# A change to a kernel

A Trainium2 kernel in raw Bass. Each change is traced through the code before it is run; then its result is given, and at the end why.

## The inputs

From the reference program:

~~~python
D_MODEL = 1024
BATCH = 1
SEQ = 256
DEPTH = 2
N_EVEN = (DEPTH + 1) // 2
N_ODD = DEPTH // 2
DN_ALPHA = (2.0 * DEPTH) ** 0.25
DN_BETA = (8.0 * DEPTH) ** -0.25
LN_EPS = 1e-5
NEG = -1e30
Q_BLOCK = 128
GM_WIDTH = D_MODEL // 2
GM_GROUPS = 4
GM_GROUP_DIM = GM_WIDTH // GM_GROUPS
GM_CHUNK = 128
MLA_HEADS = 8
MLA_NOPE = 64
MLA_ROPE = 32
MLA_V = 64
MLA_Q_RANK = D_MODEL // 4
MLA_KV_RANK = D_MODEL // 8
ROPE_BASE = 10000.0
AB_IN = 2 * GM_WIDTH + MLA_Q_RANK + MLA_KV_RANK + MLA_ROPE
AB_MIX = GM_WIDTH + MLA_HEADS * MLA_V
AB_SPLITS = (GM_WIDTH, 2 * GM_WIDTH, 2 * GM_WIDTH + MLA_Q_RANK,
             2 * GM_WIDTH + MLA_Q_RANK + MLA_KV_RANK)
NSA_HEADS = 16
NSA_GROUPS = 2
NSA_HPG = NSA_HEADS // NSA_GROUPS
NSA_DH = 64
NSA_CMP_LEN = 32
NSA_CMP_STRIDE = 16
NSA_CMP_HIDDEN = 256
NSA_SEL_LEN = 64
NSA_TOPK = 8
NSA_SEL_QBLOCK = 64
NSA_WINDOW = 512
NSA_BRANCHES = 3
NSA_KV = NSA_GROUPS * NSA_DH
C_MIX = NSA_HEADS * NSA_DH
NSA_FORCE = 1e4
MOE_GROUPS = 4
TOP_K = 2
def setup_inputs(seed=0):
    out = dict(first_inputs(seed))
    for name, value in second_inputs(seed + 1).items():
        if name != "x":
            out[name + "_2"] = value
    return out
def setup_inputs(seed=0):
    import zlib
    import numpy as np
    out = dict(_drawn_inputs(seed))
    spreads = {}
    factors = {'ab_gm_ln_b': 3.218,
     'ab_mla_q_norm': 4.335,
     'c_gate_b': 2.726,
     'mlstm_b_i_2': 45.608,
     'mlstm_norm_w_2': 3.019,
     'norm_xattn_w_2': 8.0,
     'norm_mem_w_2': 3.113,
     'norm_final_w_2': 8.411}
    for name, (base, spread) in spreads.items():
        noise = np.random.default_rng([zlib.crc32(name.encode()), seed]).standard_normal(out[name].shape)
        drawn = base * np.exp(spread * noise) if base else spread * noise
        out[name] = __import__('jax').numpy.asarray(drawn.astype(out[name].dtype))
    for name, factor in factors.items():
        out[name] = (out[name] * factor).astype(out[name].dtype)
    return out
~~~

## The kernel

This version passes the check below. Parts that the changes do not touch are left out, as marked.

~~~python
import math
from contextlib import ExitStack
import numpy as np
import concourse.bass as bass
from concourse import mybir
F32 = mybir.dt.float32
F32R = mybir.dt.float32r
I32 = mybir.dt.int32
U32 = mybir.dt.uint32
ALU = mybir.AluOpType
ACT = mybir.ActivationFunctionType
AX_X = mybir.AxisListType.X
P = 128
TOK = 256
TT = TOK // P
D = 1024
KD = D // P
SLOT = 2048
# ... lines 19 to 36 left out
class WeightRing:
    def __init__(self, core):
        self.nc = core.nc
        self.buf, self.lows = core.sb_twice("weight_ring", [P, RING, SLOT])
        self.spare, self.highs = core.sb_twice("weights_high", [P, HIGHS, SLOT])
# ... lines 42 to 48 left out
    def view(self, n, kt, cols):
        return self.buf[:, n % RING, 0:kt * cols].rearrange("p (k n) -> p k n", k=kt)
    def low(self, n, kt, cols):
        return self.lows[:, n % RING, 0:kt * cols].rearrange("p (k n) -> p k n", k=kt)
    def high(self, s, kt, cols):
        return self.highs[:, s % HIGHS, 0:kt * cols].rearrange("p (k n) -> p k n", k=kt)
    def next(self, src, split=False):
        kt, cols = src.shape[1], src.shape[2]
        n = self.tiles
        self.plan.append(("tile", n, self.view(n, kt, cols)[0:src.shape[0]], src))
# ... lines 59 to 62 left out
        return Tile(self, n, kt, cols, (self.full[n % RING], self.loaded[n % RING]), len(self.split_tiles) - 1 if split else None)
    def take(self, pe, src):
        tile = self.next(src)
        pe.wait_ge(*tile.landed)
        return tile.whole
class Tile:
    def __init__(self, ring, n, kt, cols, landed, s):
        self.ring, self.n, self.landed, self.s = ring, n, landed, s
        self.split_by = set()
        self.whole = ring.view(n, kt, cols)
        if s is not None:
            self.high, self.low = ring.high(s, kt, cols), ring.low(n, kt, cols)
    def round_high(self, act):
# ... lines 76 to 78 left out
        self.ring.nc.scalar.activation(self.high, self.whole, ACT.Copy).then_inc(self.ring.high_ready, 1)
    def leave_low(self, dve):
        dve.wait_ge(self.ring.high_ready, self.s + 1)
        self.ring.nc.vector.tensor_tensor(self.low, self.whole, self.high.bitcast(F32), ALU.subtract).then_inc(self.ring.split_ready, 1)
# ... lines 83 to 94 left out
class Core:
# ... lines 96 to 106 left out
    def sb_twice(self, name, shape, ctx=None):
        with self.nc.sbuf_tensor(name + "_rounded", shape, F32R) as rounded:
            pass
        whole = self.sb(name, shape, F32, ctx)
        return whole, rounded
    def new_sem(self, name):
        return self.ctx.enter_context(self.nc.semaphore(name))
# ... lines 114 to 206 left out
def transpose_stage(c, groups, join=True, before=None):
# ... lines 208 to 210 left out
    high = c.sig("turned_high")
# ... lines 212 to 222 left out
    def copies(eng, name, copy):
        for g, (ins, dst, who) in enumerate(groups):
            w = ins[0].shape[1]
            src = c.psum[0:w, g % 8, 0:len(ins) * P]
            if who == "both":
                split_copy(c, name, eng, dst, src.rearrange("p (a b) -> p a b", a=dst[0].shape[1]), turned.at(g + 1), high, copied[who])
# ... lines 229 to 242 left out
def split_copy(c, name, eng, dst, src, ready, high, done):
    hi, lo = dst
    if name == "act":
        eng.wait_ge(*ready)
        c.nc.scalar.activation(hi, src, ACT.Copy).then_inc(*high.up())
    else:
        done_now = done.up()
        eng.wait_ge(high.sem, high.base + done.count - done.base)
# ... lines 251 to 262 left out
def norm_stage(c, items, join=True, done=None):
# ... lines 264 to 267 left out
    def _(dve):
        for j, it in enumerate(items):
            n, w = it["src"].shape[1:]
            m = stats[:, j]
            for i in range(n):
                s = it["src"][:, i, :]
                if it["kind"] == "ln":
                    parts = max(1, w // 512)
                    for h in range(parts):
                        last = nc.vector.bn_stats(c.bn[:, i, h, :], s[:, h * (w // parts):(h + 1) * (w // parts)])
                    dve.drain()
                    nc.vector.bn_aggr(m[:, i, :], c.bn[:, i, 0:parts, :].rearrange("p a b -> p (a b)"))
# ... lines 280 to 353 left out
def rms_columns(c, parts, join=True):
    nc = c.nc
    turned, high, done = c.sig("rms_turned"), c.sig("rms_high"), c.sig("rms_split")
    groups = [(j, y, dst, k, t) for j, y, dst in parts for k in (0, 4) for t in range(TT)]
# ... lines 358 to 366 left out
    def copies(eng, which, copy):
        for g, (j, y, dst, k0, t) in enumerate(groups):
            at = lambda d: d[:, k0:k0 + 4, t * P:(t + 1) * P]
            result = c.psum[:, bank(g), :].rearrange("p (k t) -> p k t", k=4)
            if isinstance(dst, tuple):
                split_copy(c, ("act", "dve")[which], eng, tuple(at(d) for d in dst), result, turned.at(g + 1), high, done)
# ... lines 373 to 383 left out
class Job:
# ... lines 385 to 388 left out
    def claim(self, c):
# ... lines 390 to 393 left out
        self.per = next(x for x in (8, 4, 2, 1) if x <= self.kt and x * self.width <= SLOT)
        self.tiles = [c.ring.next(src[:, k:k + self.per], self.split) for k in range(0, self.kt, self.per)]
        self.ready = (c.ring.used, self.tiles[-1].n + 1)
class Rows(Job):
    def multiply(self, c, pe, pair):
        for i, tile in enumerate(self.tiles):
            tile.wait(pe)
            for t in range(TT):
                ts = slice(t * P, (t + 1) * P)
                out = c.psum[:, 2 * pair + t, 0:self.width]
                for k in range(self.per):
                    g = i * self.per + k
                    start, stop = g == 0, g == self.kt - 1
                    if self.split:
                        last = three_products(c.nc, out, [x[:, g, ts] for x in self.xT],
                                              (tile.high[:, k, :], tile.low[:, k, :]), start, stop)
                    else:
                        last = c.nc.tensor.matmul(out, self.xT[:, g, ts], tile.whole[:, k, :], start=start, stop=stop)
# ... lines 412 to 414 left out
class Cols(Job):
    def multiply(self, c, pe, pair):
        tile, = self.tiles
        tile.wait(pe)
        for m in range(self.width // P):
            ms = slice(m * P, (m + 1) * P)
            out = c.psum[:, 2 * pair, m * TOK:(m + 1) * TOK]
            for k in range(self.kt):
                start, stop = k == 0, k == self.kt - 1
                if self.split:
                    last = three_products(c.nc, out, (tile.high[:, k, ms], tile.low[:, k, ms]),
                                          [x[:, k, :] for x in self.xT], start, stop)
                else:
                    last = c.nc.tensor.matmul(out, tile.whole[:, k, ms], self.xT[:, k, :], start=start, stop=stop)
# ... lines 429 to 617 left out
MLA_H, MLA_NOPE, MLA_ROPE, MLA_V = 8, 64, 32, 64
MLA_QK = MLA_NOPE + MLA_ROPE
MLA_QR, MLA_KVR = 256, 128
# ... lines 621 to 655 left out
def ab_mixer(c, cat, ctx, ahead):
    nc, arg = c.nc, c.arg
# ... lines 658 to 660 left out
    low = sb("low", [P, TT, MLA_QR + MLA_KVR + MLA_ROPE])
# ... lines 662 to 681 left out
    jobs = [
        Rows(c.xs, w_in, 0, 512, "act", lambda r: nc.scalar.activation(u[:, :, :], r, ACT.Gelu_apprx_tanh)),
        Rows(c.xs, w_in, 512, 512, "act", lambda r: nc.scalar.activation(v[:, :, :], r, ACT.Gelu_apprx_tanh)),
        Rows(c.xs, w_in, 1024, 416, "dve", lambda r: nc.vector.tensor_copy(low[:, :, :], r))]
# ... lines 686 to 734 left out
    norm_stage(c, [
        dict(src=v[:, :, :], dst=v[:, :, :], kind="ln", eps=LN_EPS, gain=gm_g[:, :], bias=gm_b[:, :]),
        dict(src=low[:, :, 0:MLA_QR], dst=lown[:, :, 0:MLA_QR], kind="rms", eps=LN_EPS, gain=low_g[:, 0:MLA_QR], bias=None),
        dict(src=low[:, :, MLA_QR:MLA_QR + MLA_KVR], dst=lown[:, :, MLA_QR:], kind="rms", eps=LN_EPS,
# ... lines 739 to 770 left out
    def _(dve):
        kr = low[:, :, MLA_QR + MLA_KVR:]
# ... lines 773 to 796 left out
def nsa_mixer(c, cat, ctx, ahead):
    nc, arg = c.nc, c.arg
# ... lines 799 to 839 left out
    parts = (c.xh[:, :, :], input_lows[:, :, :].rearrange("p t (k s) -> p (t k) s", s=TOK))
    high = c.sig("input_high")
    def input_low(dve):
        dve.wait_ge(*high.at(1))
        nc.vector.tensor_tensor(parts[1], c.xT[:, :, :], c.xh[:, :, :].bitcast(F32), ALU.subtract).then_inc(*c.sig("input_split").up())
    projection(c, [
        Step("act", lambda act: nc.scalar.activation(c.xh[:, :, :], c.xT[:, :, :], ACT.Copy).then_inc(*high.up())),
# ... lines 847 to 849 left out
        Cols(parts, w_in, at(0), NSA_KV, "act", spread(0, lambda d, r: nc.scalar.activation(d, r, ACT.Copy))),
        Cols(parts, w_in, at(1), NSA_KV, "dve", spread(1, nc.vector.tensor_copy)),
        Cols(parts, w_in, at(2), NSA_KV, "act", spread(2, lambda d, r: nc.scalar.activation(d, r, ACT.Copy))),
        Cols(parts, w_in, at(4), NSA_KV, "dve", spread(3, nc.vector.tensor_copy))] + [
        Cols(parts, w_in, j * 256, 256, "dve" if j % 2 else "act",
# ... lines 855 to 917 left out
    def _(pe):
        for t in range(TT):
            for h in range(NSA_H):
                g, a = h // NSA_HPG, h % 2
                rows = slice(a * 64, a * 64 + 64)
                last = nc.tensor.matmul(c.psum[:, 2 * a + t, (h // 2) * NCMP:(h // 2 + 1) * NCMP],
                                        qT[rows, h // 2, t * P:(t + 1) * P], kc[rows, g * NCMP:(g + 1) * NCMP], start=True, stop=True)
# ... lines 925 to 998 left out
CH = 256
def claim_stream(c, n, gate, up, down):
    ring = c.ring
    p0, s0, loaded0 = ring.tiles, len(ring.split_tiles), list(ring.loaded)
# ... lines 1003 to 1007 left out
    return (p0, loaded0, s0), [Tile(ring, x, KD, CH, (ring.full[x % RING], loaded0[x % RING] + 16), s0 + x - p0)
                               for x in (p0, p0 + 1)]
def stream_ffn(c, n, start, then, ctx):
    nc, ring = c.nc, c.ring
# ... lines 1012 to 1016 left out
    p0, loaded0, s0 = start
# ... lines 1018 to 1030 left out
    def two_products(pe, j, i):
        if j >= 2:
            pe.wait_ge(hidden_ready.sem, hidden_ready.base + (j - 1) + U * i)
        for tile, bank in ((gate_tile(j), 0), (up_tile(j), 2)):
            pe.wait_ge(ring.split_ready, s0 + tile - p0 + 1 + 3 * U * i)
            high, low = ring.high(s0 + tile - p0, KD, CH), ring.low(tile, KD, CH)
            for m in range(2):
                for k in range(KD):
                    ms = slice(m * P, (m + 1) * P)
                    last = three_products(nc, c.psum[:, bank + j % 2, m * TOK:(m + 1) * TOK], (high[:, k, ms], low[:, k, ms]),
                                          [x[:, k, :] for x in c.xs], k == 0, k == KD - 1)
            last.then_inc(ring.used, 1)
    def third_product(pe, j, i):
# ... lines 1044 to 1047 left out
        pe.wait_ge(ring.split_ready, s0 + tile - p0 + 1 + 3 * U * i)
        high, low = ring.high(s0 + tile - p0, 2, D), ring.low(tile, 2, D)
        for t in range(TT):
            for h in range(2):
                for m in range(2):
                    ts, hs = slice(t * P, (t + 1) * P), slice(h * 512, (h + 1) * 512)
                    last = three_products(nc, c.psum[:, 4 + 2 * t + h, :],
                                          (hidden_high[:, j % 2, m, ts], hidden_low[:, j % 2, m, ts]),
                                          (high[:, m, hs], low[:, m, hs]), m == 0, m == 1)
# ... lines 1057 to 1069 left out
    def round_high(act, tile, i):
# ... lines 1071 to 1073 left out
        nc.scalar.activation(ring.high(s0 + tile - p0, 1, SLOT), ring.view(tile, 1, SLOT), ACT.Copy).then_inc(ring.high_ready, 1)
    def leave_low(dve, tile, i):
        dve.wait_ge(ring.high_ready, s0 + tile - p0 + 1 + 3 * U * i)
        w = ring.view(tile, 1, SLOT)
        nc.vector.tensor_tensor(ring.low(tile, 1, SLOT), w, ring.high(s0 + tile - p0, 1, SLOT).bitcast(F32), ALU.subtract).then_inc(ring.split_ready, 1)
# ... lines 1079 to 1159 left out
class SplitExpert:
    def __init__(self, c, p0, per, chunks, xg, squashed, hidden, outT, landed, used):
        self.c, self.p0, self.per, self.chunks, self.xg, self.outT = c, p0, per, chunks, xg, outT
        self.landed, self.used = landed, used
        self.s0 = len(c.ring.split_tiles)
# ... lines 1165 to 1167 left out
        parts = c.S_rounded[:, 1, :, :].rearrange("p k (a s) -> p a k s", a=2)
        self.xh, self.xl = parts[:, 0], parts[:, 1]
        flat = c.xl[:, :, :].rearrange("p k t -> p (k t)")
        self.hh, self.hl = (flat[:, a:a + 512].rearrange("p (j m s) -> p j m s", j=2, m=2) for a in (0, 512))
        self.rows = c.xT[:, :, :].rearrange("p k t -> p (k t)")[:, 1024:2048]
# ... lines 1173 to 1190 left out
    def parts(self, q, kt, cols):
        return self.c.ring.high(self.s0 + q, kt, cols), self.c.ring.low(self.p0 + q, kt, cols)
    def wait_split(self, pe, q, i):
        pe.wait_ge(self.c.ring.split_ready, 3 * self.chunks * i + (self.s0 + q + 1))
    def tensor(self, pe, i, wait_written, spare):
        c, nc, chunks = self.c, self.c.nc, self.chunks
        psum = c.psum
        def first(q, j, bank):
            self.wait_split(pe, q, i)
            high, low = self.parts(q, KD, CH)
            for k in range(KD):
                last = three_products(nc, psum[:, bank + j % 2, 0:CH], (self.xh[:, k, :], self.xl[:, k, :]),
                                      (high[:, k, :], low[:, k, :]), k == 0, k == KD - 1)
# ... lines 1204 to 1211 left out
        def third(j):
            self.wait_split(pe, self.down(j), i)
            pe.wait_ge(*self.nth(self.hidden_low, j + 1, i, chunks))
            high, low = self.parts(self.down(j), 2, D)
            for h in range(2):
                hs = slice(h * 512, (h + 1) * 512)
                for m in range(2):
                    last = three_products(nc, psum[:, 4 + h, :], (self.hh[:, j % 2, m, :], self.hl[:, j % 2, m, :]),
                                          (high[:, m, hs], low[:, m, hs]), j == 0 and m == 0, j == chunks - 1 and m == 1)
# ... lines 1221 to 1235 left out
        for k in range(KD):
# ... lines 1237 to 1240 left out
            last = nc.tensor.transpose(psum[:, 6 + k // 4, (k % 4) * P:(k % 4 + 1) * P], self.rows[:, k * P:(k + 1) * P], c.ident[:, :])
# ... lines 1242 to 1245 left out
    def high(self, act, q, i):
        ring = self.c.ring
        self.landed(act, self.p0 + q, i)
        before = q - HIGHS if q >= HIGHS else q - HIGHS + 3 * self.chunks - self.per
        act.wait_ge(ring.used, self.per * i + (self.p0 + before + 1))
        self.c.nc.scalar.activation(ring.high(self.s0 + q, 1, SLOT), ring.view(self.p0 + q, 1, SLOT), ACT.Copy).then_inc(ring.high_ready, 1)
    def low(self, dve, q, i):
        ring = self.c.ring
        dve.wait_ge(ring.high_ready, 3 * self.chunks * i + (self.s0 + q + 1))
        self.c.nc.vector.tensor_tensor(ring.low(self.p0 + q, 1, SLOT), ring.view(self.p0 + q, 1, SLOT),
                                       ring.high(self.s0 + q, 1, SLOT).bitcast(F32), ALU.subtract).then_inc(ring.split_ready, 1)
    EARLY = 2
    def order(self, split, squash, part, next_window, next_split):
        last = self.chunks - 1
# ... lines 1260 to 1287 left out
    def scalar(self, act, i, gate_squashed, next_window):
# ... lines 1289 to 1291 left out
            nc.scalar.activation(self.squashed[:, j % 2, 0, :], c.psum[:, j % 2, 0:CH], ACT.Silu).then_inc(gate_squashed.sem, 1)
        def part(j):
            act.wait_ge(*self.nth(self.turned, j + 1, i, self.chunks))
            nc.scalar.activation(self.hh[:, j % 2], self.hidden_columns(j), ACT.Copy).then_inc(self.hidden_high.sem, 1)
        self.order(lambda q: self.high(act, q, i), squash, part,
                   lambda: next_window and next_window(), lambda q: next_window and self.high(act, q, i + 1))
        act.wait_ge(*self.nth(self.half_made, 1, i, 1))
        nc.scalar.activation(self.rows[:, 0:512], c.psum[:, 4, :], ACT.Copy).then_inc(self.rows_act.sem, 1)
    def vector(self, dve, i, o, wait_squashed, hidden_ready, written, next_window):
        c, nc = self.c, self.c.nc
        def combine(j):
            self.used(dve, self.p0 + self.up(j), i)
            wait_squashed(j)
            nc.vector.tensor_tensor(self.hidden[:, j % 2, 0, :], self.squashed[:, j % 2, 0, :], c.psum[:, 2 + j % 2, 0:CH], ALU.mult).then_inc(hidden_ready.sem, 1)
        def part(j):
            dve.wait_ge(*self.nth(self.hidden_high, j + 1, i, self.chunks))
            nc.vector.tensor_tensor(self.hl[:, j % 2], self.hidden_columns(j), self.hh[:, j % 2].bitcast(F32), ALU.subtract).then_inc(self.hidden_low.sem, 1)
        self.order(lambda q: self.low(dve, q, i), combine, part,
                   lambda: next_window and next_window(), lambda q: next_window and self.low(dve, q, i + 1))
        self.used(dve, self.p0 + self.down(self.chunks - 1), i)
        nc.vector.tensor_copy(self.rows[:, 512:], c.psum[:, 5, :]).then_inc(self.rows_dve.sem, 1)
        dve.wait_ge(*self.nth(self.rows_turned, 1, i, 1))
        nc.vector.tensor_copy(self.outT[:, :, bass.ds(o, P)],
                              c.psum[:, 6:8, :].rearrange("p b (k s) -> p (b k) s", k=4)).then_inc(written.sem, 1)
    def wide_tensor(self, pe, i, xw, hidden_ready, written, full, spare):
        c, nc, chunks = self.c, self.c.nc, self.chunks
        psum, ring = c.psum, c.ring
        body = RING // 3
        assert (chunks - 2) % body == 0
        base = chunks * i + hidden_ready.base + 1
        def two(j, turn):
            pe.wait_ge(hidden_ready.sem, body * turn + (base + j))
            for q, bank in ((self.gate(j), 0), (self.up(j), 2)):
                sem, count = full(self.p0 + self.per * i + q)
                pe.wait_ge(sem, 16 * turn + count)
                wt = ring.view(self.p0 + q, KD, CH)
                for m in range(2):
                    for k in range(KD):
                        last = nc.tensor.matmul(psum[:, bank, m * TOK:(m + 1) * TOK], wt[:, k, m * P:(m + 1) * P], xw[:, k, :],
                                                start=(k == 0), stop=(k == KD - 1))
                last.then_inc(ring.used, 1)
        def third(j, turn, q):
            pe.wait_ge(hidden_ready.sem, body * turn + (base + j + 1))
            if j == 0:
                pe.wait_ge(written.sem, written.base + 1 + i)
            sem, count = full(self.p0 + self.per * i + q)
            pe.wait_ge(sem, 16 * turn + count)
            wt = ring.view(self.p0 + q, 2, D)
            for k in range(KD):
                for m in range(2):
                    last = nc.tensor.matmul(psum[:, 4 + k // 2, (k % 2) * TOK:(k % 2 + 1) * TOK], wt[:, m, k * P:(k + 1) * P],
                                            self.wide_hidden[:, m, :], start=(j == 0 and m == 0 and k % 2 == 0),
                                            stop=(j == chunks - 1 and m == 1), skip_group_check=True)
            last.then_inc(ring.used, 1 + (spare if j == chunks - 1 else 0))
        pe.wait_ge(*self.nth(self.hidden_high, chunks, i, chunks))
        pe.wait_ge(*self.nth(self.hidden_low, chunks, i, chunks))
        pe.drain().then_inc(self.turned.sem, chunks)
        pe.drain().then_inc(self.rows_turned.sem, 1)
        pe.drain().then_inc(self.half_made.sem, 1)
        two(0, 0)
        two(1, 0)
        third(0, 0, self.down(0))
        with pe.Fori(0, (chunks - 2) // body) as turn:
            for j in range(1, 1 + body):
                two(j + 1, turn)
                third(j, turn, self.down(j))
        third(chunks - 1, 0, self.down(chunks - 1))
    def wide_scalar(self, act, i, o, xw, gate_squashed, next_window):
        c, nc, chunks = self.c, self.c.nc, self.chunks
        nc.scalar.activation(xw, self.xg[:, :, bass.ds(o, TOK)], ACT.Copy).then_inc(self.hidden_high.sem, chunks)
        act.drain().then_inc(self.rows_act.sem, 1)
        act.drain().then_inc(c.ring.high_ready, 3 * chunks - self.EARLY)
        for j in range(chunks):
            self.used(act, self.p0 + self.gate(j), i)
            nc.scalar.activation(self.wide_squashed, self.halves(0), ACT.Silu).then_inc(gate_squashed.sem, 1)
        if next_window:
            self.high(act, 0, i + 1)
            next_window()
            self.high(act, 1, i + 1)
    def wide_vector(self, dve, i, o, wait_squashed, hidden_ready, written, next_window):
        c, nc, chunks = self.c, self.c.nc, self.chunks
        self.wait_split(dve, self.EARLY - 1, i)
        for q in range(self.EARLY):
            whole = c.ring.view(self.p0 + q, 1, SLOT)
            last = nc.vector.tensor_tensor(whole, whole, c.ring.high(self.s0 + q, 1, SLOT).bitcast(F32), ALU.add)
        dve.drain().then_inc(self.hidden_low.sem, chunks)
        dve.drain().then_inc(self.rows_dve.sem, 1)
        dve.drain().then_inc(c.ring.split_ready, 3 * chunks - self.EARLY)
        for j in range(chunks):
            self.used(dve, self.p0 + (self.up(j) if j == 0 else max(self.up(j), self.down(j - 1))), i)
            wait_squashed(j)
            nc.vector.tensor_tensor(self.wide_hidden, self.wide_squashed, self.halves(2), ALU.mult).then_inc(hidden_ready.sem, 1)
        self.used(dve, self.p0 + self.down(chunks - 1), i)
        nc.vector.tensor_copy(self.outT[:, :, bass.ds(o, TOK)],
                              c.psum[:, 4:8, :].rearrange("p b (m t) -> p (b m) t", m=2)).then_inc(written.sem, 1)
        if next_window:
            self.low(dve, 0, i + 1)
            next_window()
            self.low(dve, 1, i + 1)
    def halves(self, bank):
        return self.c.psum[:, bank, :].rearrange("p (m t) -> p m t", m=2)
SLOTS = 2 * TOK
def sparse_experts(c, n, chunks, unroll, narrow, rows, oh, pw, gate, up, down, outT, alpha, ctx, params=(), meanwhile=None):
    nc, ring = c.nc, c.ring
    width = SLOTS + TOK
    sb = lambda name, shape, dt=F32: c.sb("e_" + name, shape, dt, ctx)
    if outT is None:
        outT = sb("outT", [P, KD, width])
    xg = sb("xg", [P, KD, width]) if chunks > 1 else c.ring.spare[:, :, :].rearrange("p a b -> p (a b)")[:, 0:KD * width].rearrange("p (k s) -> p k s", k=KD)
    squashed, hidden = (c.spare_x[:, a:a + 4, :].rearrange("p (a b) t -> p a b t", a=2) for a in (0, 4))
    member, place, cnt = sb("member", [P, TT, n]), sb("place", [P, TT, n]), sb("cnt", [P, n])
    off, ends, prod = sb("off", [P, n]), sb("ends", [P, n]), sb("prod", [P, TT, 2, n])
    slot = sb("slot", [P, TT, 2])
    cnt_i, off_i = sb("cnt_i", [1, n], I32), sb("off_i", [1, n], I32)
    flat = outT[:, :, :].rearrange("p k s -> p (k s)")
    G = flat[:, 2048:3072].rearrange("p (t s) -> p t s", t=TT)
    GW = flat[:, 3072:4096].rearrange("p (t s) -> p t s", t=TT)
    iota_i, iota = flat[:, 4096:4608].bitcast(I32), flat[:, 4608:5120]
    part = flat[:, 5120:6144].rearrange("p (t s) -> p t s", t=TT)
    spread = c.PT[:, :, :].rearrange("p a b -> p (a b)").rearrange("p (s t) -> p s t", t=TOK)
    if params:
        load_params(c, params)
    joined, ranked, iotas, matrices = c.sig("members_ready"), c.sig("ranks_ready"), c.sig("iota_ready"), c.sig("matrices_ready")
    gathered, padded = c.sig("rows_gathered"), c.sig("gather_copied")
    @c.block.gpsimd
    def _(pool):
        nc.gpsimd.iota(iota_i, pattern=[[1, SLOTS]], base=0, channel_multiplier=0).then_inc(*iotas.up())
        nc.gpsimd.memset(xg[:, :, SLOTS:], 0.0)
    @c.block.vector
    def _(dve):
        nc.vector.tensor_tensor(member[:, :, :], oh[:, :, 0, :], oh[:, :, 1, :], ALU.add).then_inc(*joined.up())
        dve.wait_ge(*iotas.at(1))
        c.dve(nc.vector.tensor_copy(iota, iota_i))
        dve.wait_ge(*ranked.at(1))
        c.dve(nc.vector.tensor_copy(cnt[:, :], c.psum[:, 2, 0:n]))
        c.dve(nc.vector.tensor_tensor_scan(ends[:, :], c.ones[:, 0:n], cnt[:, :], 0.0, ALU.mult, ALU.add))
        c.dve(nc.vector.tensor_tensor(off[:, :], ends[:, :], cnt[:, :], ALU.subtract))
        nc.vector.tensor_copy(cnt_i[:, :], cnt[0:1, :])
        nc.vector.tensor_copy(off_i[:, :], off[0:1, :])
        for t in range(TT):
            last = nc.vector.scalar_tensor_tensor(place[:, t, :], c.psum[:, t, 0:n], -1.0, off[:, :], ALU.add, ALU.add)
        c.dve(last)
        dve.drain()
        c.dve(nc.vector.tensor_tensor(prod[:, :, :, :], oh[:, :, :, :], place[:, :, :].unsqueeze(2).broadcast_to([P, TT, 2, n]), ALU.mult))
        c.dve(nc.vector.tensor_reduce(slot[:, :, :], prod[:, :, :, :], AX_X, ALU.add))
        for t in range(TT):
            nc.vector.tensor_scalar(G[:, t, :], iota, slot[:, t, 0:1], None, ALU.is_equal)
            nc.vector.tensor_scalar(GW[:, t, :], iota, slot[:, t, 0:1], pw[:, t, 0:1], ALU.is_equal, ALU.mult)
            nc.vector.tensor_scalar(part[:, t, :], iota, slot[:, t, 1:2], pw[:, t, 1:2], ALU.is_equal, ALU.mult)
        dve.drain()
        for t in range(TT):
            nc.vector.scalar_tensor_tensor(G[:, t, :], iota, slot[:, t, 1:2], G[:, t, :], ALU.is_equal, ALU.add)
        nc.vector.tensor_tensor(GW, GW, part, ALU.add)
        dve.drain().then_inc(*matrices.up())
    @c.block.tensor
    def _(pe):
        pe.wait_ge(*joined.at(1))
        nc.tensor.matmul(c.psum[:, 0, 0:n], c.tri01[:, :], member[:, 0, :], start=True, stop=True)
        nc.tensor.matmul(c.psum[:, 1, 0:n], c.ones[:, :], member[:, 0, :], start=True, stop=False)
        nc.tensor.matmul(c.psum[:, 1, 0:n], c.tri01[:, :], member[:, 1, :], start=False, stop=True)
        for t in range(TT):
            last = nc.tensor.matmul(c.psum[:, 2, 0:n], c.ones[:, :], member[:, t, :], start=(t == 0), stop=(t == TT - 1))
        last.then_inc(*ranked.up())
        pe.wait_ge(*matrices.at(1))
        for k in range(KD):
            for t in range(TT):
                last = nc.tensor.matmul(c.psum[:, k, :], rows[:, t, k * P:(k + 1) * P], G[:, t, :], start=(t == 0), stop=(t == TT - 1))
            last.then_inc(*gathered.up())
# ... lines 1460 to 1480 left out
    p0 = ring.tiles
# ... lines 1482 to 1522 left out
    def two_products(pe, x, j, i, w):
# ... lines 1524 to 1529 left out
        for tile, bank in ((gate_tile(x, j), 0), (gate_tile(x, j) + 1, 2)):
            landed(pe, tile, i)
            wt = ring.view(tile, KD, CH)
# ... lines 1533 to 1537 left out
    def third_product(pe, x, j, i, w):
# ... lines 1539 to 1544 left out
        wt = ring.view(tile, 2, D)
# ... lines 1546 to 1616 left out
    def split_streams():
# ... lines 1618 to 1624 left out
        def _(act):
            o = offset(act, 0, 0)
            way.high(act, 0, 0)
            way.window_high(act, 0, o)
            way.high(act, 1, 0)
# ... lines 1630 to 1635 left out
        def _(dve):
# ... lines 1637 to 1640 left out
            way.low(dve, 0, 0)
            way.window_rest(dve, 0, o)
            way.low(dve, 1, 0)
# ... lines 1644 to 1681 left out
MOE_G, MOE_E = 4, 8
def route_hier(c, layer, ctx):
    nc, arg = c.nc, c.arg
# ... lines 1685 to 1694 left out
    oh = sb("oh", [P, TT, 2, MOE_G * MOE_E])
# ... lines 1696 to 1705 left out
    def _(dve):
# ... lines 1707 to 1739 left out
        for a in range(2):
            last = nc.vector.tensor_tensor(oh[:, :, a, :].rearrange("p t (g e) -> p t g e", g=MOE_G),
# ... lines 1742 to 1750 left out
    return oh, pw
def hier_moe(c, layer, meanwhile):
    nc, arg = c.nc, c.arg
    with ExitStack() as ctx:
        oh, pw = route_hier(c, layer, ctx)
        one = lambda v: (lambda e, j: v[bass.ds(e, 1)].rearrange("a p k f -> (a p) k f"))
        sparse_experts(c, MOE_G * MOE_E, 1, 6, 128, c.x, oh, pw,
# ... lines 1758 to 1784 left out
    arg = c.arg
# ... lines 1786 to 1817 left out
    nc, arg = c.nc, c.arg
# ... lines 1819 to 1984 left out
def cross_attention(c, layer, before, after):
    nc, arg = c.nc, c.arg
    with ExitStack() as ctx:
        sb = lambda name, shape, dt=F32: c.sb(f"x{layer}_" + name, shape, dt, ctx)
        rows, mem = sb("rows", [P, TT, D]), sb("mem", [P, TT, D])
# ... lines 1990 to 1997 left out
                Rows(memT, wkv, 512, 512, "act", cp(v[:, :, :]))]
        load_ahead(c, "mem_landed", [(mem[:, :, :], arg["mem_2"][0].rearrange("(t p) d -> p t d", p=P))])
        rms_scales(c, 1, mem, c.gain[:, :], rows, c.sig("mem_landed").now())
        projection(c, before, then=lambda: claim(c, jobs))
        rms_scales(c, 0, c.x, c.bias[:, :], c.scaled, c.sig("gain_landed").now())
        rms_columns(c, [(1, rows, memT), (0, c.scaled, c.xs)])
        load_ahead(c, "gain_landed", [
            (c.bias[:, :], bcast(arg["norm_ffn_w_2"][layer])),
            (c.gain[:, :], bcast(arg["norm_mix_w_2"][layer + 1] if layer < DEPTH - 1 else arg["norm_final_w_2"]))])
        projection(c, jobs)
        jobs = residual_jobs(c, oT, arg["xattn_w_o_2"][layer], 1.0)
        attention(c, [(t, 0) for t in range(TT)], XA_H, XA_D, ahead=claim(c, jobs),
                  q=lambda t, b, i: qT[:, i, t * P:(t + 1) * P], k=lambda b, i, nk: kT[:, i, 0:nk],
                  v=lambda b, i, s: v[:, s, i * XA_D:(i + 1) * XA_D],
                  out=lambda t, b: o[:, t, :].rearrange("p (h d) -> p h d", h=XA_H),
                  scale=XA_D ** -0.5, bias=None, paired=False, causal=False)
        rows_to_columns(c, o, oT, XA_H)
        projection(c, jobs, then=after)
F2 = 2816
FFC = F2 // CH
EXP2 = 8
def claim_dense_ffn(c):
    cols = lambda v: (lambda j: v.rearrange("(k p) (c f) -> c p k f", p=P, f=CH)[bass.ds(j, 1)].rearrange("a p k f -> (a p) k f"))
    rows = lambda v: (lambda j: v.rearrange("(c k p) n -> c p k n", p=P, k=2)[bass.ds(j, 1)].rearrange("a p k f -> (a p) k f"))
    arg = c.arg
    return claim_stream(c, FFC, cols(arg["ffn_w_gate_2"][0]), cols(arg["ffn_w_up_2"][0]), rows(arg["ffn_w_down_2"][0]))
def dense_ffn(c, start):
    with ExitStack() as ctx:
        pre_norm(c, c.bias[:, :])
        c.join()
        claims, then = hybrid_claims(c, 1)
        stream_ffn(c, FFC, start, then, ctx)
    return claims
def flat_moe(c, layer):
    nc, arg = c.nc, c.arg
    with ExitStack() as ctx:
        sb = lambda name, shape, dt=F32: c.sb("f_" + name, shape, dt, ctx)
        wr, lg = sb("wr", [P, KD, EXP2]), sb("lg", [P, TT, EXP2])
        top, topi, idx = sb("top", [P, TT, 8]), sb("topi", [P, TT, 8], U32), sb("idx", [P, TT, 2])
        iota, iota_i = sb("iota", [P, 8]), sb("iota_i", [P, 8], I32)
        zero = sb("zero", [P, EXP2])
        e1, w = sb("e1", [P, TT, 1]), sb("w", [P, TT, 2])
        oh = sb("oh", [P, TT, 2, EXP2])
        outT = sb("outT", [P, KD, SLOTS + TOK])
        rows = outT[:, :, :].rearrange("p k s -> p (k s)")[:, 0:TT * D].rearrange("p (t d) -> p t d", t=TT)
        load_params(c, [(wr[:, :, :], k_tiles(arg["router_w_2"][0]))])
        rms_scales(c, 0, c.x, c.bias[:, :], c.scaled, c.sig("gain_landed").now())
        rms_columns(c, [(0, c.scaled, c.xT)], join=False)
        @c.block.vector
        def _(dve):
            for t in range(TT):
                nc.vector.tensor_scalar(rows[:, t, :], c.scaled[:, t, :], c.rstd[:, 0, t, :], None, ALU.mult)
        @c.block.gpsimd
        def _(pool):
            nc.gpsimd.memset(zero[:, :], 0.0)
            nc.gpsimd.iota(iota_i[:, :], pattern=[[1, 8]], base=0, channel_multiplier=0)
        c.join()
        logits_stage(c, wr, zero[:, :], EXP2, lg[:, :, :])
        centred, exped = c.sig("router_centred"), c.sig("router_exp")
        @c.block.vector
        def _(dve):
            c.dve(nc.vector.tensor_copy(iota[:, :], iota_i[:, :]))
            for t in range(TT):
                c.dve(nc.vector.max(top[:, t, :], lg[:, t, :]))
                c.dve(nc.vector.max_index(topi[:, t, :], top[:, t, :], lg[:, t, :]))
            c.dve(nc.vector.tensor_copy(idx[:, :, :], topi[:, :, 0:2]))
            nc.vector.tensor_tensor(e1[:, :, :], top[:, :, 1:2], top[:, :, 0:1], ALU.subtract).then_inc(*centred.up())
            dve.wait_ge(*exped.at(1))
            c.dve(nc.vector.tensor_scalar(w[:, :, 0:1], e1[:, :, :], 1.0, None, ALU.add))
            c.dve(nc.vector.reciprocal(w[:, :, 0:1], w[:, :, 0:1]))
            c.dve(nc.vector.tensor_tensor(w[:, :, 1:2], w[:, :, 0:1], e1[:, :, :], ALU.mult))
            for t in range(TT):
                for a in range(2):
                    last = nc.vector.tensor_scalar(oh[:, t, a, :], iota[:, :], idx[:, t, a:a + 1], None, ALU.is_equal)
        @c.block.scalar
        def _(act):
            act.wait_ge(*centred.at(1))
            nc.scalar.activation(e1[:, :, :], e1[:, :, :], ACT.Exp).then_inc(*exped.up())
        c.join()
        def cols(v):
# ... lines 2078 to 2084 stand in the diff
    @c.block.sync
    def _(sp):
        def load(n, i, dst_n, src):
            if dst_n >= RING:
                sp.wait_ge(ring.used, n - RING + 1)
            kt, cols = src.shape[1:]
            sp.dma_start(ring.view(dst_n, kt, cols), src).then_inc(ring.full[dst_n % RING], 16)
        for entry in ring.plan:
            if entry[0] == "tile":
                _, n, dst, src = entry
                load(n, 0, n, src)
                continue
            if entry[0] == "experts":
                _, p0, n, chunks, unroll, turns, per, gate, up, down = entry
                def expert(x, i):
                    e, far = x + unroll * i, (per * unroll) * i
                    tile = lambda at, src: load(far + at, i, at, src)
                    if chunks == 1:
                        if x + 1 < n:
                            tile(p0 + 2 + 3 * x, gate(e + 1, 0))
                            tile(p0 + 3 + 3 * x, up(e + 1, 0))
                        tile(p0 + 2 + 3 * x + (2 if x + 1 < n else 0), down(e, 0))
                        return
                    at = p0 + per * x
                    tile(at, gate(e, 0))
                    tile(at + 1, up(e, 0))
                    for j in range(chunks - 1):
                        tile(at + 2 + 3 * j, gate(e, j + 1))
                        tile(at + 3 + 3 * j, up(e, j + 1))
                        tile(at + 4 + 3 * j, down(e, j))
                    tile(at + 3 * chunks - 1, down(e, chunks - 1))
                if chunks == 1:
                    load(p0, 0, p0, gate(0, 0))
                    load(p0 + 1, 0, p0 + 1, up(0, 0))
                with sp.Fori(0, turns) as i:
                    for x in range(unroll):
                        expert(x, i)
                for x in range(turns * unroll, n):
                    expert(x, 0)
                continue
            _, p0, n, gate, up, down = entry
            U = 6
            loops = max(0, (n - 2) // U)
            def chunk(j, first, i):
                at = p0 + 2 + 3 * first
                load(at + 3 * U * i, i, at, gate(j + 1))
                load(at + 1 + 3 * U * i, i, at + 1, up(j + 1))
                load(at + 2 + 3 * U * i, i, at + 2, down(j))
            load(p0, 0, p0, gate(0))
            load(p0 + 1, 0, p0 + 1, up(0))
            chunk(0, 0, 0)
            if loops:
                with sp.Fori(0, loops) as i:
                    for r in range(U):
                        chunk(i * U + 1 + r, 1 + r, i)
            for j in range(1 + U * loops, n - 1):
                chunk(j, j, 0)
            load(p0 + 3 * n - 1, 0, p0 + 3 * n - 1, down(n - 1))
def build(nc, arg, out):
    with ExitStack() as ctx:
        c = Core(nc, ctx)
        c.arg = arg
        c.ring = WeightRing(c)
        c.block = ctx.enter_context(nc.Block(no_gpsimd_drain=True))
        constants(c)
        rows_to_columns(c, c.x, c.xs, KD, join=False)
        def stages():
            for layer, mixer in enumerate((ab_mixer, nsa_mixer)):
                with ExitStack() as m:
                    cat = c.sb(f"cat{layer}", [P, TT, D], ctx=m)
                    jobs = residual_jobs(c, c.xs, arg[("ab_w_o", "c_w_o")[layer]][0], DN_ALPHA)
                    mixer(c, cat, m, lambda: claim(c, jobs))
                    load_ahead(c, "norm_params_landed", [(c.gain[:, :], bcast(arg["ln1_g"][layer])),
                                                         (c.bias[:, :], bcast(arg["ln1_b"][layer]))])
                    rows_to_columns(c, cat, c.xs, KD)
                projection(c, jobs)
                post_norm(c)
                claims = []
                def claim_hybrid():
                    jobs, tiles = hybrid_claims(c, 0)
# ... lines 2165 to 2216 left out
    arrays, arg = {}, {}
# ... lines 2218 to 2220 left out
        arg[name] = nc.dram_tensor(f"in_{name}_dram", a.shape, _mybir.dt.from_np(a.dtype), kind="ExternalInput").ap()
# ... lines 2222 to 2226 left out
~~~

## The check

Each version is built for the chip and then run in the instruction-level simulator with its race detector on. The run must end, and the outputs must be finite and agree with the reference within bounds. A version can fail by a data race, a semaphore race, a deadlock, NaN or inf, wrong values, a read of memory that it has not written, or a refusal by the build. The simulator fills memory that was never written with NaN and refuses most reads of bytes that still belong to an earlier tile.

## Change 1, to the kernel above

~~~diff
--- before.py
+++ after.py
@@ -2078,7 +2078,7 @@
             vv = v.rearrange("e (k p) (c f) -> e c p k f", p=P, f=CH)
             return lambda e, j: vv[bass.ds(e, 1), j:j + 1].rearrange("a b p k f -> (a b p) k f")
         down = arg["moe_w_down_2"][0].rearrange("e (c k p) n -> e c p k n", p=P, k=2)
-        sparse_experts(c, EXP2, FFC, 1, 128, rows, oh, w, cols(arg["moe_w_gate_2"][0]), cols(arg["moe_w_up_2"][0]),
+        sparse_experts(c, EXP2, FFC, 1, 64, rows, oh, w, cols(arg["moe_w_gate_2"][0]), cols(arg["moe_w_up_2"][0]),
                        lambda e, j: down[bass.ds(e, 1), j:j + 1].rearrange("a b p k n -> (a b p) k n"), outT, 1.0, ctx)
 def load_weights(c):
     ring = c.ring
~~~

### Trace

1. The only hunk alters the fifth positional argument of `sparse_experts` in `flat_moe`, the parameter `narrow`, from 128 to 64. `n` = `EXP2` = 8, `chunks` = `FFC` = 2816 // 256 = 11 and `unroll` = 1 stay. No name, shape, PSUM bank or semaphore is edited in the printed lines. `hier_moe` keeps 128.

2. Where is `narrow` read? Nothing printed between `width = SLOTS + TOK` and the `gathered` increments uses it. Allocation, `G`, `GW`, `iota`, `part` and the rank matmuls keep their shapes. Its use lies in lines 1460 to 1681, which are left out. Printed signatures show two kinds of work on a window: `tensor`/`scalar`/`vector` and `wide_tensor`/`wide_scalar`/`wide_vector`.

3. Does a 64 shrink the split window? `SplitExpert.__init__(self, c, p0, per, chunks, xg, squashed, hidden, outT, landed, used)` takes no width. Its narrow way transposes `self.rows[:, k * P:(k + 1) * P]` and stores `self.outT[:, :, bass.ds(o, P)]`, so 128 columns whatever the argument. If the argument is the row count above which an expert goes wide, experts of 65 to 128 rows move to the wide way, while those of at most 64 still fit in 128 columns. That role is the one the printed names fit; the comparison itself is not shown.

4. Does the wide window hold every expert, and stay in bounds? A token names two different experts, so a count is at most 256 = `TOK`. `off` is at most 512, and 512 + 256 = 768 = `width`. `xg` beyond 512 is set by `memset(xg[:, :, SLOTS:], 0.0)`. A wide store spills over following experts' columns. Those experts come later and rewrite them, as `third` waits on `written.base + 1 + i` and the vector queue does the stores in expert order.

5. Loop shape: `(chunks - 2) % body` is 9 % body, with `body = RING // 3`. It does not depend on `narrow`, so the assertion is evaluated as before. The loop runs down(1) to down(9), then `third(10)`. Gates 2 to 10 come from `two(j + 1, turn)`. All 11 chunks are covered: 11 × 3 = 33 tiles.

6. PSUM in the wide way. `two` fills bank 0 and bank 2, each with columns 0:256 and 256:512. The m = 0 group is finished before m = 1 starts, so its cleared bits harm nothing. `third` starts only at j = 0, m = 0, even k. For k = 1 the bits of bank 4 are clear beyond column 256, so the first product overwrites and m = 1 adds. This is the PSUM page's rule of one `first_mm` per bank and disjoint columns. Later j adds everywhere.

7. Single buffers. `two(1)` waits for hidden of chunk 0, hence after the Silu read bank 0 and the multiply read bank 2. Gate 1 in turn precedes the second Silu, so `wide_squashed` is not overwritten early. `wide_hidden` for chunk j waits on `down(j - 1)` through `max(self.up(j), self.down(j - 1))`. Chunk 10 and the final copy wait on `used` of down(10). Banks 4 to 7 are not restarted until `written`.

8. Tiles 0 and 1 were split before the branch. Does the wide way read only lows? `wide_vector` waits for both, adds `high.bitcast(F32)` back into `whole`, drains, then raises `hidden_low` by 11, for which PE waits. Later tiles are read unsplit after `full`. Counters balance: `high_ready` and `split_ready` get 2 + 31 = 33, `hidden_high`, `hidden_low` and `turned` get 11, `rows_act`, `rows_dve`, `rows_turned` and `half_made` get 1.

9. Two wide experts in a row, now far likelier with a mean count of 64: may ScalarE rewrite `xw` while PE still reads it for up(10)? The last Silu only shows gate(10) done. Then `self.high(act, 1, i + 1)` waits on `ring.used` for a tile `HIGHS` before the next expert's tile 1. The spare view of 8 × 768 = 6144 elements needs three slots of 2048. With three, that wait demands 33 + 1 - 3 + 1 = 32 tiles, beyond up(10) as the 31st. `HIGHS` itself is in an omitted line, so this closes only for three.

10. Values: wide operands are whole F32 rather than split products. Legal for TensorE, and accuracy should not worsen. More experts take the slower way.

11. Weighing: no fault is found in the printed lines. The riskiest access is the repeated write of `xw`, ordered by the `ring.used` wait in `high`; the residual risk is the unseen use of `narrow`. The forecast is a pass, with a different time.

Verdict before the run: it passes the check (chance of passing: 77 in 100).

### Result

The version read memory that it had not written, or went out of bounds.

~~~text
RuntimeError: Attempt to read data for sbuf tensor weight_ring (id: 7) accessed memory that's potentially conflicting with
  - weight_ring_rounded (line 108, 
~~~

## Trying a fix

The message names a refused read of `weight_ring`, whose bytes may belong to `weight_ring_rounded`, allocated at line 108 in `sb_twice`; the rest is cut off. Both names cover the same bytes. The split prologue runs `low` for tiles 0 and 1, which writes the remainders through `ring.low`, the rounded name. If the expert then goes wide, `wide_vector` reads those remainders through `ring.view`, the other name, as first input of its `ALU.add`. No DMA rewrites them in between. Setting `narrow` to 64 likely sends experts of 65 to 128 rows into this untested path. The repair must read the remainder under its writer's name, as F32, and still write `weight_ring`, which the matmuls of `two` read. Other printed reads through `ring.view` follow a DMA, or this add.

~~~diff
--- before.py
+++ after.py
@@ -1374,5 +1374,6 @@
         for q in range(self.EARLY):
             whole = c.ring.view(self.p0 + q, 1, SLOT)
-            last = nc.vector.tensor_tensor(whole, whole, c.ring.high(self.s0 + q, 1, SLOT).bitcast(F32), ALU.add)
+            low = c.ring.low(self.p0 + q, 1, SLOT).bitcast(F32)
+            last = nc.vector.tensor_tensor(whole, low, c.ring.high(self.s0 + q, 1, SLOT).bitcast(F32), ALU.add)
         dve.drain().then_inc(self.hidden_low.sem, chunks)
         dve.drain().then_inc(self.rows_dve.sem, 1)
~~~

The first input now carries the name under which `low` wrote it, and the output restores `weight_ring` ownership before PE reads tiles 0 and 1. Addresses, instruction count and semaphore counts stay the same, and `wait_split` still orders the read after both low writes. The main risk is a second fault in the wide path hidden by this one: the placement of `xw` and `wide_squashed` is in omitted lines. A pass is more likely than not. Chance of passing: 75 in 100.

The patched version passed the check.

The run confirms the diagnosis and shows no second fault behind it; the patched version was not run on a chip. The patch quiets the checker while the program does the same as before: the same bytes are read and written in the same order. It adds no wait and gives up neither an overlap nor any part of the change. The tries rest on omitted lines, marked as likely, for the role of `narrow`.

## Why change 1 failed

The rule that decides the case is the stated check, which refuses most reads of bytes that still belong to another tensor: outside the few reads it lets through, bytes must be read under the tensor that last wrote them.

The passing kernel holds the same lines. With `narrow` at 128 probably no expert went wide, so they did not run. The comparison is not printed.

Only the checker objects: the slot, the columns and the bits are the same under both names.

The trace in hindsight. Step 8 went wrong. It says the vector code "adds `high.bitcast(F32)` back into `whole`, drains" and turns to counting semaphores. It took `whole` to be readable because the bytes and the order were right, and never asked under which name they had last been written.

The printed code shows it: `sb_twice` returns `whole, rounded`; `view` slices `self.buf`, `low` slices `self.lows`. Crossings from rounded data into an F32 read elsewhere use the rounded handle with `.bitcast(F32)`, as for `high` in the same statement.

Step 3 had rightly inferred that 64 likely makes more experts wide, and step 11 then ranked `xw` as the riskiest access. The counts in step 8 (2 + 31 = 33, and 11) and in step 9 (32 against 31) recount correctly.

Two other statements are false, though neither bears on the failure. Step 7 says that chunk 10 waits on `used` of down(10). By `max(self.up(j), self.down(j - 1))` its multiply waits on down(9), and only the final copy waits on down(10), since `third(10)` itself needs the hidden values of chunk 10. Step 9 says that the ordering of `xw` "closes only for three". With `HIGHS` at four the wait would ask for 31 tiles, which still includes up(10).

To carry over. When a changed constant sends more work down another path, check every operand there that lies in memory held by two tensors: unless the read is one of the few that the check lets through, it must use the name of the last write, with a bitcast where the dtype differs, even where the address and the order are right.
